# A change to a kernel

A Trainium2 kernel in raw Bass. Each change is traced through the code before it is run; then its result is given, and at the end why.

## The inputs

From the reference program:

~~~python
D_MODEL = 1024
BATCH = 1
SEQ = 512
DEPTH = 1
D_MIX = D_MODEL
HEAD_DIM = 64
RWKV_WIDTH = D_MIX // 2
SB_WIDTH = D_MIX - RWKV_WIDTH
RWKV_HEADS = RWKV_WIDTH // HEAD_DIM
SB_HEADS = SB_WIDTH // HEAD_DIM
DECAY_LORA = 64
ICLR_LORA = 64
SHIFT_COLS = 3 * RWKV_WIDTH + DECAY_LORA + ICLR_LORA
RWKV_COLS = SHIFT_COLS + RWKV_WIDTH
SB_COLS = 4 * SB_WIDTH
IN_COLS = RWKV_COLS + SB_COLS
Q_BLOCK = 128
NORM_EPS = 1e-6
GN_EPS = 64e-5
N_MIXERS = 4
CHUNK = 64
CONV_K = 5
PLE_DIM = 256
GDN_QK_HEADS = 8
GDN_V_HEADS = 16
GDN_HEAD_DIM = 128
GDN_KEY_WIDTH = GDN_QK_HEADS * GDN_HEAD_DIM
GDN_VAL_WIDTH = GDN_V_HEADS * GDN_HEAD_DIM
GDN_CONV_CH = 2 * GDN_KEY_WIDTH + GDN_VAL_WIDTH
GDN_IN = GDN_CONV_CH + GDN_VAL_WIDTH + 4 * GDN_V_HEADS
M2_D_INNER = 2 * D_MODEL
M2_HEAD_DIM = 64
M2_HEADS = M2_D_INNER // M2_HEAD_DIM
M2_GROUPS = 4
M2_HEADS_PER_GROUP = M2_HEADS // M2_GROUPS
M2_STATE = 128
M2_CONV_CH = M2_D_INNER + 2 * M2_GROUPS * M2_STATE
HG_EXPAND = 128
GLA_HEADS = 4
def setup_inputs(seed=0):
    out = dict(first_inputs(seed))
    for name, value in second_inputs(seed + 1).items():
        if name != "x":
            out[name + "_2"] = value
    return out
def setup_inputs(seed=0):
    import zlib
    import numpy as np
    out = dict(_drawn_inputs(seed))
    spreads = {}
    factors = {'decay_w2': 3.48,
     'k_k': 6.434,
     'k_a': 4.229,
     'rwkv_ln_w': 4.797,
     'rwkv_ln_b': 7.968,
     'sb_norm_g': 4.571,
     'gdn_norm_w_2': 5.218,
     'moe_b_group_2': 140.477,
     'moe_b_router_2': 18.805}
    for name, (base, spread) in spreads.items():
        noise = np.random.default_rng([zlib.crc32(name.encode()), seed]).standard_normal(out[name].shape)
        drawn = base * np.exp(spread * noise) if base else spread * noise
        out[name] = jnp.asarray(drawn.astype(out[name].dtype))
    for name, factor in factors.items():
        out[name] = (out[name] * factor).astype(out[name].dtype)
    return out
~~~

## The kernel

This version passes the check below. Parts that the changes do not touch are left out, as marked.

~~~python
from contextlib import ExitStack
import math
import numpy as np
import concourse.bass as bass
from concourse import mybir
F32 = mybir.dt.float32
BF16 = mybir.dt.bfloat16
U8 = mybir.dt.uint8
U32 = mybir.dt.uint32
I32 = mybir.dt.int32
ALU = mybir.AluOpType
ACT = mybir.ActivationFunctionType
X_AXIS = mybir.AxisListType.X
P = 128
SEQ, D = 512, 1024
NT = SEQ // P
ND = D // P
# ... lines 18 to 29 left out
NEXP, NGRP, EPG, HID = 32, 4, 8, 256
PLE = 256
# ... lines 32 to 40 left out
    def step(self, name=None):
        self.k += 1
        if name is not None:
            self.names[name] = self.k
        n, self.owed = 1 + self.owed, 0
        return self.sem, self.unit * n
# ... lines 47 to 57 left out
    def at(self, name, i=None):
        if "steps" in self.names or "per iteration" in self.names:
            return self.sem, self.value(self.names[name], i)
        return self.sem, self.value(self.names.get(name, 1), i)
    def last(self):
        return self.sem, self.value(self.k, self.i)
    def end(self, i=None):
        if i is None:
            return self.sem, self.unit * self.names.get("steps", 1)
        return self.sem, (i + 2) * (self.unit * (self.per or 1))
# ... lines 68 to 75 left out
def bcast(ap, n):
    return ap.unsqueeze(2).to_broadcast([ap.shape[0], ap.shape[1], n])
def repeat(ap, n):
    return ap.unsqueeze(1).to_broadcast([ap.shape[0], n, ap.shape[1]])
def build(nc, a, out, book):
# ... lines 81 to 91 left out
    ident = sb("ident", [P, P])
    ones = sb("ones", [P, P])
# ... lines 94 to 96 left out
    LT = sb("LT", [P, P])
# ... lines 98 to 106 left out
    arena = sb("arena", [P, 20480])
    mask_by, mask_of = sb("mask_by", [P, P], BF16), sb("mask_of", [P, P], BF16)
    ps = ctx.enter_context(nc.psum_tensor("ps", [P, 8, 512], F32))
    FIXED, FSLOTS = 4, P // 2
    FIXED_GROUPS = ((0, 32, 0), (32, 32, 0), (64, 32, 1), (96, 32, 1))
    GROUPS = ((0, 32, 0), (32, 32, 0), (64, 32, 0), (96, 32, 1))
    BIG = (NEXP - FIXED) // 2
    SMALL = NEXP - BIG
    MAXT = max((2 * SEQ + BIG * 95) // 96, (2 * SEQ * SMALL // NEXP + SMALL * 31) // 32)
    MAXIT = (MAXT + 1) // 2
    NTAB = 2 * MAXIT + 2
# ... lines 118 to 120 left out
    cut = [0]
    def take(*shape):
        n = math.prod(shape)
        ap = arena[:, cut[0]:cut[0] + n]
        cut[0] += n
        assert cut[0] <= arena.shape[1], cut[0]
        if len(shape) == 2:
            return ap.rearrange("p (a b) -> p a b", a=shape[0])
        if len(shape) == 3:
            return ap.rearrange("p (a b c) -> p a b c", a=shape[0], b=shape[1])
        if len(shape) == 4:
            return ap.rearrange("p (a b c d) -> p a b c d", a=shape[0], b=shape[1], c=shape[2])
        return ap
# ... lines 134 to 149 left out
    cut[0] = 7172
# ... lines 151 to 155 left out
    gate = sb("gate", [P, D])
# ... lines 157 to 173 left out
        for q, (c0, n) in enumerate(PIECES):
# ... lines 175 to 180 left out
        for name, at, n in PARAMS:
# ... lines 182 to 207 left out
        def link(ins, name=None):
            ins.then_inc(*su_pool.step(name))
            pool.wait_ge(*su_pool.last())
# ... lines 211 to 283 left out
        def link(ins, name=None):
            ins.then_inc(*su_dve.step(name))
            dve.wait_ge(*su_dve.last())
# ... lines 287 to 315 left out
        link(dve.scalar_tensor_tensor(out=gs, in0=modc[:, 8:16], scalar=1.0, in1=par[:, PAR_G:PAR_G + 8],
                                      op0=ALU.add, op1=ALU.mult), "scales")
# ... lines 318 to 325 left out
    cut[0] = 0
# ... lines 327 to 356 left out
    HALF = (slice(0, HD), slice(HD, P))
    QUARTER = [slice(r * QB, r * QB + QB) for r in range(4)]
    WID = [SEQ - j * P for j in range(NT)]
    OFF = (0, 512, 1024, 896)
# ... lines 361 to 408 left out
        for j, c0 in enumerate(wq_cols):
# ... lines 410 to 693 left out
        def link(ins, name=None):
            ins.then_inc(*S.step(name))
            act.wait_ge(*S.last())
        after(act, SETUP[:2])
        S = lo_act
# ... lines 699 to 714 left out
        S = rw_act
# ... lines 716 to 723 left out
            def weights(h):
                act.wait_ge(*rw_pe.at(f"sb R {h}", n))
                act.activation(wt[:, h, :], ZP[h], ACT.Exp).then_inc(*rw_act.step(f"sb weights {h}"))
# ... lines 727 to 817 left out
        def link(ins, name=None):
            ins.then_inc(*S.step(name))
            pool.wait_ge(*S.last())
        after(pool, SETUP)
        S = lo_pool
# ... lines 823 to 834 left out
        S = rw_pool
# ... lines 836 to 854 left out
        def link(ins, name=None):
            ins.then_inc(*S.step(name))
            dve.wait_ge(*S.last())
# ... lines 858 to 860 left out
        S = lo_dve
# ... lines 862 to 864 left out
        link(dve.scalar_tensor_tensor(out=lora, in0=lora, scalar=mu, in1=loraraw[:, 1:SEQ + 1], op0=ALU.mult, op1=ALU.add))
# ... lines 866 to 876 left out
        S = rw_dve
# ... lines 878 to 1000 left out
    cut[0] = 0
# ... lines 1002 to 1064 left out
        def link(ins, name=None):
            ins.then_inc(*o1_dve.step(name))
            dve.wait_ge(*o1_dve.last())
# ... lines 1068 to 1088 left out
    cut[0] = 0
# ... lines 1090 to 1130 left out
    gate_rows = nc.dram_tensor("gate_rows", (HD, SEQ), F32, kind="Internal").ap()
# ... lines 1132 to 1137 left out
    last = Stage(steps("last_head_products"), steps("last_head_vector"), steps("last_head_scalar"),
                 ago=Stage(loop.pe, loop.dve, loop.act, LOOPS - 1))
# ... lines 1140 to 1156 left out
    def _(sp):
        sp.wait_ge(*o1_pe.at("y 3 1"))
        qkv_cols = ((0, 0, P), (P, D, P), (2 * P, 2 * D, 2 * P))
        for dst, c0, each in qkv_cols:
# ... lines 1161 to 1169 left out
        for d in range(2):
            rows = gate_rows.flatten().rearrange("(a n) -> a n", a=1)[:, 48 * d * SEQ:(48 * d + 2) * SEQ]
            sp.dma_start(XD[:, 2 * d:2 * d + 2, :].rearrange("p b t -> p (b t)"), rows.to_broadcast([P, 2 * SEQ])).then_inc(gr_in.sem, 16)
        sp.wait_ge(*first.pe.at("projected"))
        for dst, c0, each in qkv_cols:
# ... lines 1175 to 1177 left out
        def gate_sums_in(n):
            for d in range(2):
                at = slice((48 * d + 2 * n) * SEQ, (48 * d + 2 * n + 2) * SEQ) if isinstance(n, int) else bass.ds(n * 2 * SEQ + 48 * SEQ * d, 2 * SEQ)
                rows = gate_rows.flatten().rearrange("(a n) -> a n", a=1)[:, at]
# ... lines 1182 to 1200 left out
    def _(pe):
# ... lines 1202 to 1329 left out
        def levels(s, scan):
            for lv in range(1, LEVELS):
                top, joined = lv == LEVELS - 1, lv == LEVELS - 2
                for st in range(3):
                    if st < 2:
# ... lines 1335 to 1340 left out
                        if top:
                            for m in (0, 2, 1, 3, 4, 6, 5, 7):
                                to, of = HALF if m % 4 < 2 else HALF[::-1]
# ... lines 1344 to 1476 left out
        def link(ins, S, name=None):
            ins.then_inc(*S.step(name))
            act.wait_ge(*S.last())
        after(act, OUT1)
        S = ab_act
# ... lines 1482 to 1689 left out
    def _(dve):
        def link(ins, S, name=None):
            ins.then_inc(*S.step(name))
            dve.wait_ge(*S.last())
        after(dve, OUT1)
        S = ab_dve
# ... lines 1696 to 1713 left out
        def gate_sums():
            dve.wait_ge(*ab_pe.at("sums"))
            sums = ps[:, 1, 0:256].rearrange("p (t c) -> p t c", t=NT)
            link(dve.tensor_copy(pre[:, 3, :, :], sums[:, :, 0:32]), S)
            link(dve.tensor_copy(pre[:, 6, :, :], sums[:, :, 32:64]), S)
            link(dve.tensor_tensor(pre[:, 5, :, :], pre[:, 6, :, :], pre[:, 3, :, :], ALU.subtract), S, "sums")
# ... lines 1720 to 1725 left out
        def taps_of(s):
            if s.ago:
                dve.wait_ge(*s.dve.last())
            src = tapsof.rearrange("p n w j -> p n (w j)")[:, next_head(s, 1), :].rearrange("p a c -> p (a c)")
            link(dve.tensor_scalar(taps.rearrange("p w j -> p (w j)"), src, 1.0, None, ALU.mult), s.dve, "taps")
        def columns(s):
            two = next_head(s, 2)
            src = pre[:, 0:3, :, :].rearrange("p q t (d h) -> p (q t d) h", d=2)[:, :, two]
            link(dve.tensor_scalar(pcg[:, 0:3, :, :].rearrange("p q t (d e) -> p (q t d) e", d=2), src, 1.0, None, ALU.mult), s.dve, "columns")
        def scan_columns(s, scan):
            if scan:
                dve.wait_ge(*s.act.at(f"qS {NT - 1}", s.i))
            src = pre[:, 3:7, :, :].rearrange("p q t (d h) -> p (q t d) h", d=2)[:, :, next_head(s, 2)]
            dve.tensor_scalar(pcg[:, 3:7, :, :].rearrange("p q t (d e) -> p (q t d) e", d=2), src, 1.0, None, ALU.mult)\
               .then_inc(*s.dve.step("scan columns"))
        def convolve(s, j):
            raw = ps[:, 6 + PLACE[j] % 2, :]
            dve.wait_ge(*s.act.at(f"centre {j}", s.i))
            for w in (1, 3, 0, 4):
                off = w - TAPS // 2
                to = slice(max(0, -off), SEQ - max(0, off))
                of = slice(max(0, off), SEQ - max(0, -off))
# ... lines 1748 to 1980 left out
    cut[0] = 0
    sets = [take(6 * ND * HID), W[:].rearrange("p h n -> p (h n)")]
    lng, lnb = take(2, D), take(2, D)
# ... lines 1984 to 1987 left out
    rb = take(NGRP + NEXP)
    lg = take(NT, NGRP + NEXP)
    desc = take(EPG)
    ohg, gex, geq = take(NT, NGRP), take(NT, NGRP), take(NT, NGRP)
    prod = take(NT * NGRP, EPG)
    e8, e8b, eq8, oh1, oh2 = [take(NT, EPG) for _ in range(5)]
# ... lines 1994 to 2020 stand in the diff
    wpp = hTall[:, 0:2 * D].rearrange("p (k n) -> p k n", k=2)
    pT = hTall[:, 2 * D:3 * D].rearrange("p (k t) -> p k t", k=2)
    idxu = sb("idxu", [P, NTAB], U32)
    idxf = sb("idxf", [P, 2], U32)
    etab = sb("etab", [1, 2 * NTAB], I32)
    nit = sb("nit", [1, 1], I32)
# ... lines 2027 to 2029 left out
    yd = nc.dram_tensor("expert_rows", (2 * SEQ, D), F32, kind="Internal").ap()
    ring = [sets[1][:, 4096 * s:4096 * s + 4096].rearrange("p (k n) -> p k n", k=4) for s in range(3)]
    w_out2 = a["gdn_w_out_2"][0].rearrange("(k p) n -> p k n", p=P)
    o2_pe, o2_dve, o2_act, o2_pool = steps("out2_products"), steps("out2_vector"), steps("out2_scalar"), steps("out2_pool")
    o2_in = [sem(f"out2_weights_in{s}") for s in range(3)]
    ln_in, rt_in, x2_out, p_in = sem("layernorm_in"), sem("router_in"), sem("x2_rows_out"), sem("p_in")
    KW = ND * HID
    KINDS = ("gate", "up", "down")
    fixed_in = [[sem(f"fixed_{n}_in{b}") for b in range(2)] for n in KINDS]
# ... lines 2039 to 2046 stand in the diff
        t, h = bank // 2, bank % 2
        for k in range(lo, hi):
            pe.matmul(ps[:, bank, :], yT[:, k, t * P:(t + 1) * P], ring[0][:, k, 512 * h:512 * h + 512], start=(k == 0), stop=False)
    def layernorm(dve, act_steps, S, t, which, name, eps, halves):
        def link(ins, n=None):
            ins.then_inc(*S.step(n))
            dve.wait_ge(*S.last())
# ... lines 2054 to 2059 left out
        link(dve.scalar_tensor_tensor(out=xtok[:, t, :], in0=xtok[:, t, :], scalar=mv[:, t, 0:1], in1=lng[:, which, :],
                                      op0=ALU.subtract, op1=ALU.mult))
        dve.wait_ge(*act_steps.at(f"{name} rstd {t}"))
        link(dve.scalar_tensor_tensor(out=xtok[:, t, :], in0=xtok[:, t, :], scalar=lrs[:, t:t + 1], in1=lnb[:, which, :],
                                      op0=ALU.mult, op1=ALU.add), f"{name} {t}")
# ... lines 2065 to 2067 left out
        act.wait_ge(*S.last())
        act.activation(lrs[:, t:t + 1], lrs[:, t:t + 1], ACT.Exp, scale=-0.5).then_inc(*S.step(f"{name} rstd {t}"))
    @runs("sync")
# ... lines 2071 to 2077 stand in the diff
                sp.dma_start(x2d[k * SEQ + t * P:k * SEQ + (t + 1) * P, :], xtok[:, t, :]).then_inc(x2_out, 16)
        sp.wait_ge(*loop.pe.at("projected", LOOPS - 1))
        for c in range(4):
# ... lines 2081 to 2085 left out
            if c == 3:
                sp.wait_ge(*o2_pe.at("y 0"))
            sp.dma_start(ring[c % 3], w_out2[:, 4 * c:4 * c + 4, :]).then_inc(o2_in[c % 3], 16)
        for w in range(2):
            for dst, name in ((lng, "ln_g_2"), (lnb, "ln_b_2")):
                sp.dma_start(dst[:, w, :], flat(name)[:, w * D:(w + 1) * D].to_broadcast([P, D])).then_inc(ln_in, 16)
        for dst, name, c0, n in ((wr, "moe_w_group_2", 0, NGRP), (wr, "moe_w_router_2", NGRP, NEXP)):
# ... lines 2093 to 2100 stand in the diff
        sp.wait_ge(*o2_pe.at("y 2"))
        fixed_load(1, 2)
        for t in range(NT - 1):
            keep_rows(t)
        sp.wait_ge(*o2_pe.at(f"h {NT - 1}"))
# ... lines 2106 to 2112 stand in the diff
            pe.wait_ge(*o2_dve.at(f"x2 {t}"))
            for k in range(ND):
                mm = pe.transpose(ps[:, 2 * t + k // 4, P * (k % 4):P * (k % 4) + P], xtok[:, t, k * P:(k + 1) * P], ident[:])
            mm.then_inc(*o2_pe.step(f"x^T {t}"))
        def logits(t):
            pe.wait_ge(*o2_act.at(f"hT {t}"))
            for k in range(ND):
                mm = pe.matmul(ps[:, 0, NL * t:NL * t + NL], hT[:, k, t * P:(t + 1) * P], wr[:, k, :], start=(k == 0), stop=(k == ND - 1))
            return mm
        NL = NGRP + NEXP
        after(pe, GDN)
        for c in range(4):
            pe.wait_ge(o2_in[c % 3], 16 * (c // 3 + 1))
            for t in range(NT):
                if c == 3 and t == NT - 1:
                    turn_x2(0)
                for h in range(2):
# ... lines 2130 to 2135 left out
                    if c == 3:
                        mm.then_inc(*o2_pe.step(f"h {t}" if h else f"half {t}"))
            if c < 3:
                mm.then_inc(*o2_pe.step(f"y {c}"))
# ... lines 2140 to 2163 stand in the diff
            act.wait_ge(*o2_pe.at(f"x^T {t}"))
            act.activation(hT[:, :, t * P:(t + 1) * P], ps[:, 2 * t:2 * t + 2, :].rearrange("p b (k c) -> p (b k) c", k=4), ACT.Copy)\
               .then_inc(*o2_act.step(f"hT {t}"))
        after(act, GDN)
        rsqrt_of(act, o2_dve, o2_act, 0, "x2")
        rsqrt_of(act, o2_dve, o2_act, 1, "x2")
        keep_xT(0)
        rsqrt_of(act, o2_dve, o2_act, 2, "x2")
        keep_xT(1)
# ... lines 2173 to 2180 stand in the diff
        act.activation(dd, dd, ACT.Exp).then_inc(*o2_act.step("exp experts"))
        o2_act.close()
    @runs("gpsimd")
    def _(pool):
        after(pool, GDN)
        for j in range(EPG):
# ... lines 2187 to 2193 stand in the diff
        pool.wait_ge(*o2_pe.at(f"h {NT - 1}"))
        pool.memset(xg, 0.0).then_inc(*o2_pool.step("token rows zeroed"))
        o2_pool.close()
    ex = {e: steps(f"experts_{n}") for e, n in (("pe", "products"), ("dve", "vector"), ("act", "scalar"), ("pool", "pool"))}
    ex0 = {e: steps(f"fixed_tiles_{n}") for e, n in (("pe", "products"), ("dve", "vector"), ("act", "scalar"), ("pool", "pool"))}
    ex_w = [[steps(f"experts_{n}_in{b}", 16) for b in range(2)] for n in KINDS]
    ex_g = [sem(f"experts_tokens_in{b}") for b in range(2)]
    ex_y = [sem(f"experts_rows_out{b}") for b in range(2)]
# ... lines 2202 to 2205 left out
    def clamp(dve, b, i):
        S = of_tile("dve", i)
        dve.wait_ge(*of_tile("pe", i).at(f"gate {b}", i))
# ... lines 2209 to 2212 left out
        S = of_tile("dve", i)
# ... lines 2214 to 2219 left out
        S = of_tile("dve", i)
# ... lines 2221 to 2226 left out
    def _(dve):
        def link(ins, name=None):
            ins.then_inc(*o2_dve.step(name))
            dve.wait_ge(*o2_dve.last())
        def first_max(onehot, x, m, eq, n):
            link(dve.tensor_reduce(m, x, X_AXIS, ALU.max))
            link(dve.tensor_tensor(eq, x, bcast(m, n), ALU.is_equal))
            link(dve.tensor_tensor(eq, eq, repeat(desc[:, 0:n], NT), ALU.mult))
            link(dve.tensor_reduce(wa, eq, X_AXIS, ALU.max))
            link(dve.tensor_tensor(onehot, eq, bcast(wa, n), ALU.is_equal))
        after(dve, GDN)
        dve.wait_ge(ln_in, 64)
        for t in range(NT):
            def add_mixed(h):
                hs = slice(512 * h, 512 * h + 512)
                dve.wait_ge(*o2_pe.at(f"h {t}" if h else f"half {t}"))
                link(dve.scalar_tensor_tensor(out=xtok[:, t, hs], in0=xtok[:, t, hs], scalar=ALPHA, in1=ps[:, 2 * t + h, :],
                                              op0=ALU.mult, op1=ALU.add))
            layernorm(dve, o2_act, o2_dve, t, 0, "x2", LN_EPS, add_mixed)
        dve.wait_ge(*o2_pe.at("logits"))
        dve.wait_ge(rt_in, 64)
# ... lines 2248 to 2314 stand in the diff
        link(dve.tensor_tensor(picked, pick8, repeat(code, 2 * NT), ALU.mult))
        link(dve.tensor_reduce(st_, picked, X_AXIS, ALU.add))
        link(dve.tensor_scalar(ia, st_, 1024.0, None, ALU.is_ge))
# ... lines 2318 to 2326 stand in the diff
        link(dve.tensor_tensor(qk_, qk_, fac8, ALU.mult))
        link(dve.tensor_tensor(pk_, rd, qk_, ALU.subtract))
        link(dve.tensor_scalar(ia, ia, -96.0, 96.0, ALU.mult, ALU.add))
        link(dve.tensor_tensor(pk_, pk_, ia, ALU.add))
        link(dve.tensor_tensor(Ak, repeat(iota, 2 * NT), bcast(pk_, P), ALU.is_equal))
        link(dve.tensor_tensor(Bk, repeat(iota[:, 0:NTAB], 2 * NT), bcast(st_, NTAB), ALU.is_equal))
        link(dve.tensor_tensor(Bk, Bk, bcast(tok8, NTAB), ALU.mult), "rows")
# ... lines 2334 to 2336 left out
        dve.wait_ge(*ex0["pe"].at("indices"))
        link(dve.tensor_scalar(idxu[:], ps[:, 7, 0:NTAB], float(NOROW), None, ALU.add), "tokens")
        dve.wait_ge(*o2_act.at("exp groups"))
        link(dve.tensor_reduce(gsum4, gex, X_AXIS, ALU.add))
        dve.wait_ge(*o2_act.at("exp experts"))
# ... lines 2342 to 2351 left out
        n_it = iterations(dve)
        S = ex["dve"]
# ... lines 2354 to 2366 left out
    def _(sp):
# ... lines 2368 to 2370 left out
        n_it = iterations(sp)
        for s in loads:
            s.credit(sp)
        with sp.Fori(0, n_it) as i:
            for s in loads:
                s.begin(i)
# ... lines 2377 to 2383 stand in the diff
            for s in loads:
                s.close()
    @runs("gpsimd")
    def _(pool):
        def column(dst, src, S):
            pool.tensor_tensor(spare2[:, 0:1], ones[:, 0:1], ones[:, 0:1], ALU.mult).then_inc(*S.step())
            pool.tensor_copy(icol[:, dst:dst + 1], src).then_inc(*S.step())
            pool.wait_ge(*S.last())
            pool.tensor_tensor(spare2[:, 1:2], ones[:, 0:1], ones[:, 0:1], ALU.mult).then_inc(*S.step())
        def gather(b, src, S, then):
            column(b, src, S)
# ... lines 2395 to 2402 stand in the diff
        S = ex0["pool"]
        pool.wait_ge(*o2_dve.at("fixed tokens"))
        pool.wait_ge(x2_out, 32 * NT)
        gather(0, idxf[:, 0:1], S, (fixed_g[0], 16))
        gather(1, idxf[:, 1:2], S, (fixed_g[1], 16))
        pool.wait_ge(*o2_dve.at("tokens"))
        pool.wait_ge(fixed_g[0], 16)
        pool.wait_ge(*ex0["pe"].at("first xg^T"))
        gather(0, idxu[:, 0:1], S, (ex_g[0], 16))
        pool.wait_ge(fixed_g[1], 16)
# ... lines 2413 to 2420 stand in the diff
        S.credit(pool)
        with pool.Fori(0, n_it) as i:
            S.begin(i)
            for b in range(2):
                pool.wait_ge(*ex["pe"].at(f"xg^T {b}", i if b else i - 1))
# ... lines 2426 to 2434 stand in the diff
        def turn(b):
# ... lines 2436 to 2445 stand in the diff
            for f in range(2):
                mm = pe.transpose(ps[:, 4, f * P:(f + 1) * P], gh[:, b, :].rearrange("p (c f) -> p f c", f=2)[:, f, :], ident[:])
            return mm
        def down(b, groups):
# ... lines 2450 to 2456 left out
        S = ex0["pe"]
        pe.wait_ge(fixed_g[0], 16)
        turn(0).then_inc(*S.step("first xg^T"))
        for b in range(2):
            o = 1 - b
# ... lines 2462 to 2468 stand in the diff
                    mm = pe.matmul(ps[:, 7, 0:NTAB], Ak[:, j, :], Bk[:, j, :], start=(j == 0), stop=(j == 2 * NT - 1))
                mm.then_inc(*S.step("indices"))
                pe.wait_ge(fixed_g[1], 16)
# ... lines 2472 to 2474 left out
            pe.wait_ge(*ex0["dve"].at(f"hidden {b}"))
            turn_hidden(b).then_inc(*S.step(f"h^T {b}"))
            pe.wait_ge(*ex0["act"].at(f"h^T {b}"))
            pe.wait_ge(fixed_in[2][b], 32)
            if b:
                pe.wait_ge(*ex0["dve"].at("y 0"))
            down(b, FIXED_GROUPS).then_inc(*S.step(f"down {b}"))
        S.close()
        o2_pe.close()
        n_it = iterations(pe)
        S = ex["pe"]
# ... lines 2486 to 2505 left out
    def _(act):
# ... lines 2507 to 2526 left out
        n_it = iterations(act)
        S = ex["act"]
# ... lines 2529 to 2533 left out
    yg = yTall.rearrange("p (t k d) -> p t k d", t=NT, k=2)
    co_in = [[sem(f"combine_in{t}_{k}") for k in range(2)] for t in range(NT)]
# ... lines 2536 to 2539 left out
    fin_pe, fin_dve, fin_act = steps("last_products"), steps("last_vector"), steps("last_scalar")
    co_pool = steps("combine_pool")
# ... lines 2542 to 2544 left out
    def _(pool):
        n_it = iterations(pool)
        for e in ("pe", "dve", "act"):
            pool.wait_ge(*ex[e].end(n_it - 1))
        for b in range(2):
            pool.wait_ge(ex_g[b], 16 * n_it + 16)
            pool.wait_ge(ex_y[b], 16 * n_it + 16)
        pool.tensor_tensor(spare2[:, 2:3], ones[:, 0:1], ones[:, 0:1], ALU.mult).then_inc(*co_pool.step("rows out"))
        co_pool.close()
# ... lines 2554 to 2565 stand in the diff
        sp.wait_ge(stores, 16 * len(PARTS))
# ... lines 2567 to 2575 stand in the diff
                for k in range(2):
                    mm = pe.matmul(ps[:, 2 * t + h, :], pT[:, k, t * P:(t + 1) * P], wpp[:, k, 512 * h:512 * h + 512], start=(k == 0),
                                   stop=(k == 1))
            mm.then_inc(*fin_pe.step(f"proj {t}"))
        def turn_x(t):
            pe.wait_ge(*fin_dve.at(f"x3 {t}"))
            pe.wait_ge(*fin_act.at(f"xT {t - 1}" if t else f"proj {NT - 1}"))
            for k in range(ND):
                mm = pe.transpose(ps[:, 6 + k // 4, P * (k % 4):P * (k % 4) + P], xtok[:, t, k * P:(k + 1) * P], ident[:])
            mm.then_inc(*fin_pe.step(f"x^T {t}"))
        turn_x(0)
        pe.wait_ge(fin_in, 16)
        for t in range(NT):
# ... lines 2589 to 2592 left out
            for h in range(2):
# ... lines 2594 to 2596 left out
                mm.then_inc(*fin_pe.step(f"gate {t}" if h else f"half {t}"))
                if h == 0 and t < NT - 1:
                    turn_x(t + 1)
        fin_pe.close()
    @runs("scalar")
    def _(act):
        def link(ins, name=None):
            ins.then_inc(*fin_act.step(name))
# ... lines 2605 to 2614 stand in the diff
               .then_inc(*fin_act.step(f"xT {t}"))
        def sigmoid_x(t, c0, n):
# ... lines 2617 to 2626 left out
        for t, c0, n in PARTS:
# ... lines 2628 to 2632 left out
    def _(dve):
        def link(ins, name=None):
            ins.then_inc(*fin_dve.step(name))
            dve.wait_ge(*fin_dve.last())
# ... lines 2637 to 2648 left out
        n_it = iterations(dve)
# ... lines 2650 to 2684 left out
def compose(nc, names, shapes, dtypes):
    args = {n: nc.dram_tensor(f"in_{n}_dram", s, d, kind="ExternalInput").ap() for n, s, d in zip(names, shapes, dtypes)}
    return args, nc.dram_tensor("out_0_dram", (1, SEQ, D), F32, kind="ExternalOutput").ap()
# ... lines 2688 to 2707 left out
~~~

## The check

Each version is built for the chip and then run in the instruction-level simulator with its race detector on. The run must end, and the outputs must be finite and agree with the reference within bounds. A version can fail by a data race, a semaphore race, a deadlock, NaN or inf, wrong values, a read of memory that it has not written, or a refusal by the build. The simulator fills memory that was never written with NaN and refuses most reads of bytes that still belong to an earlier tile.

## Change 1, to the kernel above

~~~diff
--- before.py
+++ after.py
@@ -1994,27 +1994,25 @@
     gmax, gsum4, v1, v2, dd, wa, wb = [take(NT) for _ in range(7)]
     pick = take(2, NT, NEXP)
     both = take(NT, NEXP)
-    sums = take(NT + 1, NEXP)
     cnt, starts, held_by, key, pos, big, code = [take(NEXP) for _ in range(7)]
     iota = take(P)
     tok8 = take(2 * NT)
     rk, rd, lim, st_, qk_, pk_, ia, fac8, r3, neg = [take(2 * NT) for _ in range(10)]
-    etf = take(2 * NTAB)
-    tmp1 = take(MAXIT)
+    nf = take(1)
     cm, tiles2, ends2, starts2 = [take(2, NEXP) for _ in range(4)]
     picked = take(2 * NT, NEXP)
     rows_b = take(2 * NT, FIXED)
-    shared_at = cut[0]
+    pkf, rkf = take(2 * NT, FIXED), take(2 * NT)
+    cmpd, keyc = take(NEXP), take(1)
+    cmpt, etf, pidx = take(2, NEXP), take(2), take(1)
     gh = take(2, HID)
     hgT = take(2, 2, P)
-    ptok = arena[:, shared_at:shared_at + NT * PLE].rearrange("p (t c) -> p t c", t=NT)
+    ptok = lng[:, 0, :].rearrange("p (t c) -> p t c", t=NT)
     yTall = yT[:].rearrange("p k t -> p (k t)")
     hTall = hT[:].rearrange("p k t -> p (k t)")
     xg = yTall[:, 0:2 * D].rearrange("p (b d) -> p b d", b=2)
     xgT = yTall[:, 2 * D:4 * D].rearrange("p (b k t) -> p b k t", b=2, k=ND)
     yrow = yTall[:, 4 * D:6 * D].rearrange("p (b d) -> p b d", b=2)
-    cmp32 = yTall[:, 4 * D:4 * D + NEXP * NEXP].rearrange("p (a b) -> p a b", a=NEXP)
-    cmpt = yTall[:, 4 * D:4 * D + 2 * NTAB * NEXP].rearrange("p (a b) -> p a b", b=NEXP)
     Ak = yTall[:, 6 * D:7 * D].rearrange("p (j r) -> p j r", j=2 * NT)
     Bk = yTall[:, 7 * D:7 * D + 2 * NT * NTAB].rearrange("p (j n) -> p j n", j=2 * NT)
     rows_a = yTall[:, 7 * D + 512:8 * D].rearrange("p (j r) -> p j r", j=2 * NT)
@@ -2039,8 +2037,10 @@
     fin_p_in = sem("last_projection_in")
     def piece(b, j, lane):
         return sets[b][:, KW * (2 * j + lane):KW * (2 * j + lane) + KW]
-    def weights(b, j, lane):
-        return piece(b, j, lane).rearrange("p (k n) -> p k n", k=(ND, ND, 2)[j])
+    def fixed_piece(b, j, lane):
+        return hTall[:, KW * lane:KW * lane + KW] if (b, j) == (0, 0) else piece(b, j, lane)
+    def weights(b, j, lane, of=piece):
+        return of(b, j, lane).rearrange("p (k n) -> p k n", k=(ND, ND, 2)[j])
     def expert_rows(name, e):
         return a[name][0].rearrange("g e (p k) n -> (g e) p (k n)", p=P)[bass.ds(e, 1)].rearrange("a p n -> p (a n)")
     def first_part(pe, bank, lo, hi):
@@ -2071,7 +2071,7 @@
     def _(sp):
         def fixed_load(b, j):
             for lane in range(2):
-                sp.dma_start(piece(b, j, lane), expert_rows(f"moe_w_{KINDS[j]}_2", 2 * b + lane)).then_inc(fixed_in[j][b], 16)
+                sp.dma_start(fixed_piece(b, j, lane), expert_rows(f"moe_w_{KINDS[j]}_2", 2 * b + lane)).then_inc(fixed_in[j][b], 16)
         def keep_rows(t):
             sp.wait_ge(*o2_dve.at(f"x2 {t}"))
             for k in range(2):
@@ -2093,8 +2093,7 @@
             sp.dma_start(dst[:, :, c0:c0 + n], a[name][0].rearrange("(k p) n -> p k n", p=P)).then_inc(rt_in, 16)
         for name, c0, n in (("moe_b_group_2", 0, NGRP), ("moe_b_router_2", NGRP, NEXP)):
             sp.dma_start(rb[:, c0:c0 + n], flat(name).to_broadcast([P, n])).then_inc(rt_in, 16)
-        sp.dma_start(ptok, a["p_2"][0, 0].rearrange("(t p) c -> p t c", p=P)).then_inc(p_in, 16)
-        for j in range(3):
+        for j in range(1, 3):
             fixed_load(0, j)
         sp.wait_ge(*o2_pe.at("y 1"))
         fixed_load(1, 1)
@@ -2106,7 +2105,8 @@
         fixed_load(1, 0)
         keep_rows(NT - 1)
         sp.wait_ge(*o2_pe.at("logits"))
-        sp.dma_start(wpp, a["pe_w_proj_2"][0].rearrange("(k p) n -> p k n", p=P)).then_inc(fin_p_in, 16)
+        fixed_load(0, 0)
+        sp.dma_start(ptok, a["p_2"][0, 0].rearrange("(t p) c -> p t c", p=P)).then_inc(p_in, 16)
     @runs("tensor")
     def _(pe):
         def turn_x2(t):
@@ -2140,24 +2140,28 @@
         turn_x2(1)
         turn_x2(2)
         pe.wait_ge(rt_in, 64)
-        for t in range(NT - 1):
-            logits(t)
+        logits(0)
+        logits(1)
         turn_x2(NT - 1)
+        logits(2)
         logits(NT - 1).then_inc(*o2_pe.step("logits"))
-        pe.wait_ge(p_in, 16)
+        pe.wait_ge(*o2_dve.at("picks"))
+        for t in range(NT):
+            pe.matmul(ps[:, 7, (t + 1) * NEXP:(NT + 1) * NEXP].rearrange("p (n e) -> p n e", e=NEXP), ones[:], repeat(both[:, t, :], NT - t),
+                      start=(t == 0), stop=False, skip_group_check=True)
+        pe.matmul(ps[:, 7, 0:NT * NEXP], LT[:], both.rearrange("p t e -> p (t e)"), start=False, stop=True, skip_group_check=True)\
+          .then_inc(*o2_pe.step("ranks"))
         for k in range(2):
-            for t in range(NT):
-                mm = pe.transpose(ps[:, 4 + k, t * P:(t + 1) * P], ptok[:, t, k * P:(k + 1) * P], ident[:])
-        mm.then_inc(*o2_pe.step("p^T"))
-        pe.wait_ge(*o2_dve.at("picks"))
-        pe.matmul(ps[:, 7, 0:NT * NEXP], LT[:], both.rearrange("p t e -> p (t e)"), start=True, stop=False)
-        pe.wait_ge(*o2_dve.at("sums"))
-        pe.matmul(ps[:, 7, 0:NT * NEXP], ones[:], sums[:, 0:NT, :].rearrange("p t e -> p (t e)"), start=False, stop=True)
-        pe.matmul(ps[:, 7, NT * NEXP:(NT + 1) * NEXP], ones[:], sums[:, NT, :], start=True, stop=True).then_inc(*o2_pe.step("ranks"))
-        pe.wait_ge(*o2_dve.at("fixed rows"))
-        for j in range(2 * NT):
-            mm = pe.matmul(ps[0:FSLOTS, 6, 0:FIXED], rows_a[:, j, :], rows_b[:, j, :], start=(j == 0), stop=(j == 2 * NT - 1))
+            pe.wait_ge(*o2_dve.at(f"fixed rows {k}"))
+            for j in range(NT * k, NT * k + NT):
+                mm = pe.matmul(ps[0:FSLOTS, 6, 0:FIXED], rows_a[:, j, :], rows_b[:, j, :], start=(j == 0), stop=(j == 2 * NT - 1))
         mm.then_inc(*o2_pe.step("fixed indices"))
+        pe.wait_ge(*o2_dve.at("compared"))
+        pe.matmul(ps[:, 5, 0:NEXP], ones[0:NEXP, :], cmpd[0:NEXP, :], start=True, stop=True).then_inc(*o2_pe.step("order"))
+        pe.wait_ge(*o2_dve.at("table ends"))
+        for lane in range(2):
+            mm = pe.matmul(ps[0:1, 4, NTAB * lane:NTAB * lane + NTAB], etf[:, lane:lane + 1], ident[:, 0:NTAB], start=True, stop=True)
+        mm.then_inc(*o2_pe.step("table"))
     @runs("scalar")
     def _(act):
         def keep_xT(t):
@@ -2173,8 +2177,6 @@
         keep_xT(2)
         rsqrt_of(act, o2_dve, o2_act, 3, "x2")
         keep_xT(3)
-        act.wait_ge(*o2_pe.at("p^T"))
-        act.activation(pT, ps[:, 4:6, :], ACT.Copy).then_inc(*o2_act.step("p^T"))
         act.wait_ge(*o2_dve.at("shifted groups"))
         act.activation(gex, gex, ACT.Exp).then_inc(*o2_act.step("exp groups"))
         act.wait_ge(*o2_dve.at("v2 - v1"))
@@ -2187,7 +2189,7 @@
             pool.memset(desc[:, j:j + 1], float(EPG - j)).then_inc(*o2_pool.step())
         pool.iota(iota, [[1, P]], base=0, channel_multiplier=0, allow_small_or_imprecise_dtypes=True).then_inc(*o2_pool.step())
         pool.iota(tok8, [[P, 2 * NT]], base=-NOROW, channel_multiplier=1, allow_small_or_imprecise_dtypes=True).then_inc(*o2_pool.step())
-        pool.memset(sums[:, 0, :], 0.0).then_inc(*o2_pool.step())
+        pool.iota(pidx, [[0, 1]], base=0, channel_multiplier=1, allow_small_or_imprecise_dtypes=True).then_inc(*o2_pool.step())
         pool.memset(held_by, 0.0).then_inc(*o2_pool.step())
         pool.wait_ge(*o2_pool.last())
         pool.memset(held_by[:, 0:FIXED], float(FSLOTS)).then_inc(*o2_pool.step("constants"))
@@ -2248,67 +2250,81 @@
         dve.wait_ge(*o2_pool.at("constants"))
         link(dve.tensor_tensor(lg, ps[:, 0, 0:NT * (NGRP + NEXP)].rearrange("p (t c) -> p t c", t=NT), repeat(rb, NT), ALU.add))
         gl, el = lg[:, :, 0:NGRP], lg[:, :, NGRP:NGRP + NEXP]
-        first_max(ohg, gl, gmax, geq, NGRP)
-        link(dve.tensor_tensor(gex, gl, bcast(gmax, NGRP), ALU.subtract), "shifted groups")
-        for t in range(NT):
-            dve.tensor_tensor(prod[:, NGRP * t:NGRP * t + NGRP, :], el[:, t, :].rearrange("p (g j) -> p g j", g=NGRP),
-                              bcast(ohg[:, t, :], EPG), ALU.mult).then_inc(*o2_dve.step())
-        dve.wait_ge(*o2_dve.last())
+        def by_group(ap):
+            return ap.rearrange("p t (g j) -> p t g j", g=NGRP)
+        def over_experts(ap):
+            return ap.unsqueeze(3).to_broadcast([P, NT, NGRP, EPG])
+        def over_groups(ap):
+            return ap.unsqueeze(2).to_broadcast([P, NT, NGRP, EPG])
+        ROUND = 2.0 ** 23
+        def nearest(out, x):
+            link(dve.tensor_scalar(out, x, ROUND, ROUND, ALU.add, ALU.subtract))
+        link(dve.tensor_reduce(gmax, gl, X_AXIS, ALU.max))
+        link(dve.tensor_tensor(gex, gl, bcast(gmax, NGRP), ALU.subtract))
+        link(dve.scalar_tensor_tensor(out=geq, in0=gex, scalar=0.0, in1=repeat(desc[:, 0:NGRP], NT), op0=ALU.is_equal, op1=ALU.mult),
+             "shifted groups")
+        link(dve.tensor_reduce(wa, geq, X_AXIS, ALU.max))
+        link(dve.tensor_tensor(ohg, geq, bcast(wa, NGRP), ALU.is_equal))
+        link(dve.tensor_tensor(prod.rearrange("p (t g) j -> p t g j", t=NT), by_group(el), over_experts(ohg), ALU.mult))
         link(dve.tensor_reduce(e8, prod.rearrange("p (t g) j -> p t j g", t=NT), X_AXIS, ALU.add))
         first_max(oh1, e8, v1, eq8, EPG)
         link(dve.scalar_tensor_tensor(out=e8b, in0=oh1, scalar=-1e30, in1=e8, op0=ALU.mult, op1=ALU.add))
         first_max(oh2, e8b, v2, eq8, EPG)
+        link(dve.tensor_tensor(e8b, oh1, oh2, ALU.add))
+        link(dve.tensor_tensor(by_group(both), over_experts(ohg), over_groups(e8b), ALU.mult), "picks")
         for k, oh in ((0, oh1), (1, oh2)):
-            for t in range(NT):
-                dve.tensor_tensor(pick[:, k, t, :].rearrange("p (g j) -> p g j", g=NGRP), bcast(ohg[:, t, :], EPG),
-                                  repeat(oh[:, t, :], NGRP), ALU.mult).then_inc(*o2_dve.step())
+            dve.tensor_tensor(by_group(pick[:, k, :, :]), over_experts(ohg), over_groups(oh), ALU.mult).then_inc(*o2_dve.step())
         dve.wait_ge(*o2_dve.last())
-        link(dve.tensor_tensor(both, pick[:, 0, :, :], pick[:, 1, :, :], ALU.add), "picks")
-        for t in range(NT):
-            link(dve.tensor_tensor(sums[:, t + 1, :], sums[:, t, :], both[:, t, :], ALU.add), "sums")
         pick8 = pick.rearrange("p k t e -> p (k t) e")
         link(dve.tensor_tensor(rows_b, pick8[:, :, 0:FIXED], bcast(tok8, FIXED), ALU.mult))
         link(dve.tensor_tensor(dd, v2, v1, ALU.subtract), "v2 - v1")
+        ranks = ps[:, 7, 0:NT * NEXP].rearrange("p (t e) -> p t e", t=NT)
         dve.wait_ge(*o2_pe.at("ranks"))
         for k in range(2):
-            dve.tensor_tensor(picked[:, NT * k:NT * k + NT, :], pick[:, k, :, :],
-                              ps[:, 7, 0:NT * NEXP].rearrange("p (t e) -> p t e", t=NT), ALU.mult).then_inc(*o2_dve.step())
+            dve.tensor_tensor(pkf[:, NT * k:NT * k + NT, :], pick[:, k, :, 0:FIXED], ranks[:, :, 0:FIXED], ALU.mult).then_inc(*o2_dve.step())
         dve.wait_ge(*o2_dve.last())
-        link(dve.tensor_reduce(rk, picked, X_AXIS, ALU.add))
-        link(dve.tensor_tensor(rows_a, repeat(iota[:, 0:FSLOTS], 2 * NT), bcast(rk, FSLOTS), ALU.is_equal), "fixed rows")
+        link(dve.tensor_reduce(rkf, pkf, X_AXIS, ALU.add))
+        for k in range(2):
+            js = slice(NT * k, NT * k + NT)
+            dve.tensor_tensor(rows_a[:, js, :], repeat(iota[:, 0:FSLOTS], NT), bcast(rkf[:, js], FSLOTS), ALU.is_equal)\
+               .then_inc(*o2_dve.step(f"fixed rows {k}"))
         link(dve.tensor_tensor(cnt, ps[:, 7, NT * NEXP:(NT + 1) * NEXP], held_by, ALU.subtract))
         link(dve.tensor_scalar(cnt, cnt, 0.0, None, ALU.max))
         link(dve.scalar_tensor_tensor(out=key, in0=cnt, scalar=float(NEXP), in1=iota[:, 0:NEXP], op0=ALU.mult, op1=ALU.subtract))
-        link(dve.tensor_tensor(cmp32, repeat(key, NEXP), bcast(key, NEXP), ALU.is_gt))
+        link(dve.tensor_tensor(cmpd[0:NEXP, :], key[0:NEXP, :], ident[0:NEXP, 0:NEXP], ALU.mult))
+        link(dve.tensor_reduce(keyc[0:NEXP, :], cmpd[0:NEXP, :], X_AXIS, ALU.add))
+        link(dve.tensor_scalar(cmpd[0:NEXP, :], key[0:NEXP, :], keyc[0:NEXP, 0:1], None, ALU.is_lt), "compared")
         dve.wait_ge(*o2_pe.at("fixed indices"))
         for lane in range(2):
             dve.tensor_scalar(idxf[FSLOTS * lane:FSLOTS * lane + FSLOTS, :], ps[0:FSLOTS, 6, lane:FIXED:2], float(NOROW), None, ALU.add)\
                .then_inc(*o2_dve.step("fixed tokens"))
-        link(dve.tensor_reduce(pos, cmp32, X_AXIS, ALU.add))
-        link(dve.tensor_scalar(big, pos, float(BIG), None, ALU.is_lt))
-        link(dve.tensor_tensor(cm[:, 0, :], big, cnt, ALU.mult))
+        place = ps[:, 5, 0:NEXP]
+        dve.wait_ge(*o2_pe.at("order"))
+        link(dve.scalar_tensor_tensor(out=cm[:, 0, :], in0=place, scalar=float(BIG), in1=cnt, op0=ALU.is_lt, op1=ALU.mult))
         link(dve.tensor_tensor(cm[:, 1, :], cnt, cm[:, 0, :], ALU.subtract))
-        link(dve.tensor_scalar(cm[:, 1, :], cm[:, 1, :], 3.0, None, ALU.mult))
-        link(dve.tensor_scalar(tiles2, cm, 0.0, None, ALU.is_gt))
-        for j in range(1, 6):
-            link(dve.scalar_tensor_tensor(out=tiles2, in0=cm, scalar=float(96 * j), in1=tiles2, op0=ALU.is_gt, op1=ALU.add))
+        for L, m in ((0, 96), (1, 32)):
+            dve.tensor_scalar(tiles2[:, L, :], cm[:, L, :], (m - 1) / 2, 1.0 / m, ALU.add, ALU.mult).then_inc(*o2_dve.step())
+        dve.wait_ge(*o2_dve.last())
+        nearest(tiles2, tiles2)
         for L in range(2):
-            link(dve.tensor_tensor_scan(ends2[:, L, :], ones[:, 0:NEXP], tiles2[:, L, :], 0.0, ALU.mult, ALU.add))
-        link(dve.tensor_tensor(etf[0:1, 0:1], ends2[0:1, 0, NEXP - 1:NEXP], ends2[0:1, 1, NEXP - 1:NEXP], ALU.max))
-        link(dve.tensor_scalar(tmp1[0:1, 0:MAXIT], iota[0:1, 0:MAXIT], 2.0, etf[0:1, 0:1], ALU.mult, ALU.is_lt))
-        link(dve.tensor_reduce(etf[0:1, 0:1], tmp1[0:1, 0:MAXIT], X_AXIS, ALU.add))
-        link(dve.tensor_copy(nit[:], etf[0:1, 0:1]))
-        for L in range(2):
-            dve.tensor_tensor(cmpt[0:1, L * NTAB:(L + 1) * NTAB, :], bcast(iota[0:1, 0:NTAB], NEXP), repeat(ends2[0:1, L, :], NTAB), ALU.is_ge)\
-               .then_inc(*o2_dve.step())
+            dve.tensor_tensor_scan(ends2[:, L, :], ones[:, 0:NEXP], tiles2[:, L, :], 0.0, ALU.mult, ALU.add).then_inc(*o2_dve.step())
         dve.wait_ge(*o2_dve.last())
-        link(dve.tensor_reduce(etf[0:1, :], cmpt[0:1, :, :], X_AXIS, ALU.add))
-        link(dve.tensor_scalar(etab[:], etf[0:1, :], float(NEXP - 1), None, ALU.min), "tables")
+        link(dve.tensor_scalar(cmpt, ends2, pidx[:, 0:1], None, ALU.is_le))
+        link(dve.tensor_reduce(etf, cmpt, X_AXIS, ALU.add), "table ends")
+        link(dve.tensor_tensor(nf[0:1, :], ends2[0:1, 0, NEXP - 1:NEXP], ends2[0:1, 1, NEXP - 1:NEXP], ALU.max))
+        link(dve.tensor_scalar(nf[0:1, :], nf[0:1, :], 0.5, 0.25, ALU.mult, ALU.add))
+        nearest(nit[:], nf[0:1, :])
+        dve.wait_ge(*o2_pe.at("table"))
+        link(dve.tensor_scalar(etab[:], ps[0:1, 4, 0:2 * NTAB], float(NEXP - 1), None, ALU.min), "tables")
+        link(dve.tensor_scalar(big, place, float(BIG), None, ALU.is_lt))
         link(dve.tensor_tensor(starts2, ends2, tiles2, ALU.subtract))
-        link(dve.tensor_tensor(starts, starts2[:, 0, :], starts2[:, 1, :], ALU.subtract))
+        link(dve.scalar_tensor_tensor(out=starts, in0=starts2[:, 0, :], scalar=1024.0, in1=starts2[:, 1, :], op0=ALU.add, op1=ALU.subtract))
         link(dve.tensor_tensor(starts, starts, big, ALU.mult))
-        link(dve.tensor_tensor(starts, starts, starts2[:, 1, :], ALU.add))
-        link(dve.scalar_tensor_tensor(out=code, in0=big, scalar=1024.0, in1=starts, op0=ALU.mult, op1=ALU.add))
+        link(dve.tensor_tensor(code, starts, starts2[:, 1, :], ALU.add))
+        for k in range(2):
+            dve.tensor_tensor(picked[:, NT * k:NT * k + NT, :], pick[:, k, :, :], ranks, ALU.mult).then_inc(*o2_dve.step())
+        dve.wait_ge(*o2_dve.last())
+        link(dve.tensor_reduce(rk, picked, X_AXIS, ALU.add))
         link(dve.tensor_reduce(lim, pick8[:, :, 0:FIXED], X_AXIS, ALU.add))
         link(dve.scalar_tensor_tensor(out=rd, in0=lim, scalar=-float(FSLOTS), in1=rk, op0=ALU.mult, op1=ALU.add))
         link(dve.tensor_scalar(neg, rd, 0.0, -4096.0, ALU.is_lt, ALU.mult))
@@ -2318,9 +2334,8 @@
         link(dve.scalar_tensor_tensor(out=st_, in0=ia, scalar=-1024.0, in1=st_, op0=ALU.mult, op1=ALU.add))
         link(dve.tensor_scalar(fac8, ia, -2.0, 3.0, ALU.mult, ALU.add))
         link(dve.tensor_tensor(r3, rd, fac8, ALU.mult))
-        link(dve.tensor_scalar(qk_, r3, 96.0, None, ALU.is_ge))
-        for j in range(2, 6):
-            link(dve.scalar_tensor_tensor(out=qk_, in0=r3, scalar=float(96 * j), in1=qk_, op0=ALU.is_ge, op1=ALU.add))
+        link(dve.tensor_scalar(qk_, r3, -95.0 / 2, 1.0 / 96, ALU.add, ALU.mult))
+        nearest(qk_, qk_)
         link(dve.tensor_tensor(st_, st_, qk_, ALU.add))
         link(dve.tensor_tensor(st_, st_, neg, ALU.add))
         link(dve.tensor_scalar(fac8, ia, 64.0, 32.0, ALU.mult, ALU.add))
@@ -2377,7 +2392,8 @@
             for b in range(2):
                 e = [expert(2 * i + b, lane) for lane in range(2)]
                 for j in range(3):
-                    sp.wait_ge(*ex0["pe"].at(f"{KINDS[j]} {b}"))
+                    if (b, j) != (0, 0):
+                        sp.wait_ge(*ex0["pe"].at(f"{KINDS[j]} {b}"))
                     sp.wait_ge(*ex["pe"].at(f"{KINDS[j]} {b}", i - 1))
                     for lane in range(2):
                         sp.dma_start(piece(b, j, lane), expert_rows(f"moe_w_{KINDS[j]}_2", e[lane])).then_inc(*ex_w[j][b].step("in"))
@@ -2395,8 +2411,9 @@
             pool.indirect_dma_start(out=xg[:, b, :], out_offset=None, in_=x2d,
                                     in_offset=bass.IndirectOffsetOnAxis(ap=icol[:, b:b + 1], axis=0),
                                     bounds_check=2 * SEQ - 1, oob_is_err=False).then_inc(*then)
-        def scatter(b, src, S, then):
+        def scatter(b, src, S, made, then):
             column(2 + b, src, S)
+            pool.wait_ge(*made)
             pool.indirect_dma_start(out=yd, out_offset=bass.IndirectOffsetOnAxis(ap=icol[:, 2 + b:3 + b], axis=0),
                                     in_=yrow[:, b, :], in_offset=None,
                                     bounds_check=2 * SEQ - 1, oob_is_err=False).then_inc(*then)
@@ -2413,8 +2430,7 @@
         pool.wait_ge(*ex0["pe"].at("xg^T 1"))
         gather(1, idxu[:, 1:2], S, (ex_g[1], 16))
         for b in range(2):
-            pool.wait_ge(*ex0["dve"].at(f"y {b}"))
-            scatter(b, idxf[:, b:b + 1], S, (ex_y[b], 16))
+            scatter(b, idxf[:, b:b + 1], S, ex0["dve"].at(f"y {b}"), (ex_y[b], 16))
         S.close()
         n_it = iterations(pool)
         S = ex["pool"]
@@ -2426,9 +2442,8 @@
                 pool.wait_ge(*ex0["pe"].end())
                 pool.wait_ge(*S.last())
                 gather(b, idxu[:, bass.ds(2 * i + 2 + b, 1)], S, (ex_g[b], 16))
-                pool.wait_ge(*ex["dve"].at(f"y {b}", i))
                 pool.wait_ge(ex_y[b], 16 * (i + 1))
-                scatter(b, idxu[:, bass.ds(2 * i + b, 1)], S, (ex_y[b], 16))
+                scatter(b, idxu[:, bass.ds(2 * i + b, 1)], S, ex["dve"].at(f"y {b}", i), (ex_y[b], 16))
             S.close()
     @runs("tensor")
     def _(pe):
@@ -2436,10 +2451,10 @@
             for k in range(ND):
                 mm = pe.transpose(ps[:, k // 4, P * (k % 4):P * (k % 4) + P], xg[:, b, :].rearrange("p (c k) -> p k c", k=ND)[:, k, :], ident[:])
             return mm
-        def projection(b, j, groups):
+        def projection(b, j, groups, of=piece):
             for k in range(ND):
                 for c0, m, lane in groups:
-                    mm = pe.matmul(ps[c0:c0 + m, 2 + j, 0:HID], xgT[:, b, k, c0:c0 + m], weights(b, j, lane)[:, k, :], start=(k == 0),
+                    mm = pe.matmul(ps[c0:c0 + m, 2 + j, 0:HID], xgT[:, b, k, c0:c0 + m], weights(b, j, lane, of)[:, k, :], start=(k == 0),
                                    stop=(k == ND - 1))
             return mm
         def turn_hidden(b):
@@ -2462,7 +2477,7 @@
             pe.wait_ge(*ex0["act"].at("xg^T 1" if b else "first xg^T"))
             for j in range(2):
                 pe.wait_ge(fixed_in[j][b], 32)
-                projection(b, j, FIXED_GROUPS).then_inc(*S.step(f"{KINDS[j]} {b}"))
+                projection(b, j, FIXED_GROUPS, fixed_piece).then_inc(*S.step(f"{KINDS[j]} {b}"))
             if b == 0:
                 pe.wait_ge(*o2_dve.at("rows"))
                 for j in range(2 * NT):
@@ -2554,12 +2569,13 @@
     @runs("sync")
     def _(sp):
         n_it = iterations(sp)
+        sp.wait_ge(*ex0["pe"].at("gate 0"))
+        sp.dma_start(wpp, a["pe_w_proj_2"][0].rearrange("(k p) n -> p k n", p=P)).then_inc(fin_p_in, 16)
         sp.wait_ge(*ex["pe"].at("down 0", n_it - 1))
         sp.dma_start(wpg, a["pe_w_gate_2"][0].rearrange("(k p) n -> p k n", p=P)).then_inc(fin_in, 16)
         sp.wait_ge(*co_pool.at("rows out"))
         for t in range(NT):
-            for k in range(2):
-                sp.dma_start(yg[:, t, k, :], yd[k * SEQ + t * P:k * SEQ + (t + 1) * P, :]).then_inc(co_in[t][k], 16)
+            sp.dma_start(yg[:, t, 0, :], yd[t * P:(t + 1) * P, :]).then_inc(co_in[t][0], 16)
         for t, c0, n in PARTS:
             sp.wait_ge(*fin_dve.at(f"out {t} {c0}"))
             sp.dma_start(out[0, t * P:(t + 1) * P, c0:c0 + n], xtok[:, t, c0:c0 + n]).then_inc(stores, 16)
@@ -2567,9 +2583,14 @@
     @runs("tensor")
     def _(pe):
         n_it = iterations(pe)
+        pe.wait_ge(*ex["act"].end(n_it - 1))
+        pe.wait_ge(p_in, 16)
+        for k in range(2):
+            for t in range(NT):
+                mm = pe.transpose(ps[:, k, t * P:(t + 1) * P], ptok[:, t, k * P:(k + 1) * P], ident[:])
+        mm.then_inc(*fin_pe.step("p^T"))
         pe.wait_ge(*ex["dve"].end(n_it - 1))
-        pe.wait_ge(*ex["act"].end(n_it - 1))
-        pe.wait_ge(*o2_act.at("p^T"))
+        pe.wait_ge(*fin_act.at("p^T"))
         pe.wait_ge(fin_p_in, 16)
         for t in range(NT):
             for h in range(2):
@@ -2605,10 +2626,16 @@
             act.wait_ge(*fin_act.last())
         n_it = iterations(act)
         act.wait_ge(*ex["pe"].end(n_it - 1))
+        act.wait_ge(*fin_pe.at("p^T"))
+        act.activation(pT, ps[:, 0:2, :], ACT.Copy).then_inc(*fin_act.step("p^T"))
         for t in range(NT):
             act.wait_ge(*fin_pe.at(f"proj {t}"))
             act.activation(pproj[:, t, :].rearrange("p (h c) -> p h c", h=2), ps[:, 2 * t:2 * t + 2, :], ACT.Copy)\
                .then_inc(*fin_act.step(f"proj {t}"))
+            if t == 0:
+                act.wait_ge(*co_pool.at("rows out"))
+                for i in range(NT):
+                    act.dma_start(yg[:, i, 1, :], yd[SEQ + i * P:SEQ + (i + 1) * P, :]).then_inc(co_in[i][1], 16)
         def keep_x(t):
             act.wait_ge(*fin_pe.at(f"x^T {t}"))
             act.activation(xT[:, t, :, :].rearrange("p k c -> p (k c)").rearrange("p (h c) -> p h c", h=2), ps[:, 6:8, :], ACT.Copy)\
~~~

### Trace

1. The diff, in order.
- Arena: `sums`, `tmp1`, `shared_at` and the long `etf` go. `nf`, `pkf`, `rkf`, `cmpd`, `keyc`, a small `cmpt`, a two-column `etf` and `pidx` come. `ptok` moves to `lng[:, 0, :]`, and `cmp32` leaves `yTall`.
- `fixed_piece` puts the gate weights of pair 0 in `hTall`.
- sync: `fixed_load(0, 0)` and `ptok` are issued after "logits", and `wpp` later.
- tensor: ranks in bank 7 are formed by broadcast matmuls. The fixed indices wait in two halves. "order" (bank 5) and "table" (bank 4) are new.
- scalar and gpsimd: the early p^T goes, and `pidx` iota replaces a memset.
- vector: routing is rewritten with `nearest`.
- Expert loop: one wait is skipped for (0, 0), and scatter waits for its rows after the index copy.
- Tail: p^T in banks 0 and 1, and half of the `yg` loads issued from the scalar engine.

2. Space. BIG = 14 and SMALL = 18. MAXT = max(2354 // 96 = 24, 1134 // 32 = 35) = 35, MAXIT = 18 and NTAB = 38. Removed columns: 160 + 76 + 18 = 254. Added: 1 + 32 + 8 + 32 + 1 + 64 + 2 + 1 = 141. The arena cut shrinks. `ptok` needs 4·256 = 1024 columns, exactly `lng[:, 0, :]`.

3. Does `ptok` overwrite layer-norm gains still in use? The x2 layernorm uses `which` 0 for all t. The ptok load follows `sp.wait_ge(*o2_pe.at("logits"))`, and logits(3) follows hT 3, x^T 3 and "x2 3". Those reads are over.

4. `hTall` reuse. KW = 2048, so lanes 0 and 1 fill all 4096 columns. Their load waits for "logits", after the last read of hT. `wpp` goes to columns 0:2048 after `ex0["pe"].at("gate 0")`, which increments on the last matmul reading both lanes; the Trainium skill on TensorE says matmuls complete in program order. pT (columns 2048:3072) is written after the expert loop. With piece (0, 0) not read by the fixed tiles, skipping the ex0 wait in the loop loses nothing.

5. Bank 7 ranks. t = 0 writes columns 32:160 with start=True, clearing the bank's bits; t = 1 writes 64:160, t = 2 96:160, t = 3 128:160, all adding. LT writes 0:128 with start=False: columns 0:32 have clear bits and are overwritten, while 32:128 add. The PSUM page states both behaviours. Block t holds the earlier tiles' totals plus its own prefix; block 4 holds the total. Correct.

6. Waits among the engines. PE: picks, ranks, fixed rows 0 and 1, fixed indices, compared, order, table ends, table. DVE gives "compared" before waiting for "fixed indices", and "table ends" before waiting for "table". No cycle. `place` in bank 5 and `ranks` in bank 7 are read before "rows"; the index matmuls into bank 7 wait for "rows", and hidden-layer transposes wait for later DVE steps.

7. Order and table values. `cmpd[p, e]` is key[e] < key[p], with the diagonal reduced to `keyc`; the ones matmul over 32 partitions counts larger keys, as `pos` did. `etf[p, L]` counts ends ≤ p, and the identity moves it to partition 0. Both agree with the removed forms.

8. `nearest(out, x)` computes x + 2^23, then − 2^23, in fp32. Tile counts for m = 96: c = 0 gives 47.5/96 = 0.4948, to 0; c = 1 gives 0.5052, to 1; c = 96 gives 1.4948, to 1; c = 97 gives 1.5052, to 2. For `nf`, n = 5 gives 2.75, to 3; n = 6 gives 3.25, to 3. At or above 2^23 the fp32 spacing is 1, so these positive arguments round correctly.

9. Can an argument be negative? `link(dve.tensor_scalar(qk_, r3, -95.0 / 2, 1.0 / 96, ALU.add, ALU.mult))` followed by `nearest(qk_, qk_)`. For r3 = 0 the argument is −47.5/96 = −0.4948. Just below 2^23 the fp32 spacing is 0.5. The sum 8388607.5052 lies between 8388607.5 and 8388608, and is 0.0052 from the former. It becomes 8388607.5, and the subtraction leaves −0.5 instead of 0. For r3 = 23 the argument is −0.2552, again −0.5; r3 = 24 gives −0.2448, which rounds to 0.

10. Does anything repair −0.5? `st_` gets `qk_` added, then `neg`, which is 0 for rd ≥ 0. `Bk` is `is_equal` of integer iota against `st_`, so a start minus 0.5 matches no column. Rows with rd 0 to 23 of a 96-row expert (factor 1) and rd 0 to 7 of a 32-row expert (factor 3, r3 ≤ 21) vanish from the table. Negative rd is harmless because `neg` = −4096 discards those entries anyway.

11. Are there such rows? The fixed tiles hold at most 4·64 = 256 of 1024 assignments, so at least 768 remain, and every expert with a remainder has an rd = 0 row. This happens on every input.

12. Consequence. The missing entries leave idle slots at NOROW, which gather and scatter skip through the bounds check. `yd` is an Internal DRAM tensor; its printed writers are the two scatter forms only. The lost rows are never written, yet the tail reads all of `yd` into `yg` for the combine. Never-written memory holds NaN, so the tail's loads of `yd` read NaN. An initialisation of `yd` in lines left out would make it finite wrong values instead; no printed line does so.

13. Remaining places. scatter's `column` rewrites `icol` after `ex_y` in the loop, so the earlier scatter has finished. p^T writes banks 0 and 1 after the scalar engine's end, and proj waits for fin_act "p^T" before reusing them. The DVE readers of the loop's banks are partly left out. The scalar-issued `yg` loads wait for "rows out" and use their own semaphores `co_in[i][1]`. No printed line shows a race.

14. Weighing: the −0.5 from `nearest` is certain on every schedule and loses rows of every remaining expert. Unwritten `yd` rows are then read for the combine. The forecast is NaN, with finite wrong values or a reported unwritten read as the nearest alternatives.

Verdict before the run: it produces NaN or inf (chance of passing: 4 in 100).

### Result

The version produced NaN or inf.

~~~text
NonfiniteError: expert_rows has 129024 nan elements, 98.4375%
~~~

## Trying a fix

Steps 9 to 12 found it. `expert_rows` is `yd`; 129024 NaN elements are 126 rows of 1024, and 98.4375% makes the access one 128-row block. `ROUND = 2.0 ** 23` keeps −0.5, losing low `rd` rows. A repair of the constant needs fp32 spacing 1 on both sides.

~~~diff
--- before.py
+++ after.py
@@ -2257,5 +2257,5 @@
         def over_groups(ap):
             return ap.unsqueeze(2).to_broadcast([P, NT, NGRP, EPG])
-        ROUND = 2.0 ** 23
+        ROUND = 1.5 * 2.0 ** 23
         def nearest(out, x):
             link(dve.tensor_scalar(out, x, ROUND, ROUND, ALU.add, ALU.subtract))
~~~

12582912 is exact in fp32, and every sum stays between 2^23 and 2^24, where the spacing is 1. So −0.4948 becomes 0, and the positive tile counts and `nit` keep their values; no argument is a tie. No step count or space total changes. The risks are rounding of the first operation's result in some form other than fp32, and a tail race or wrong value that the NaN hid. Chance of passing: 84 in 100.

The patched version passed the check.

The pass confirms that the changed constant closes the fault, and that no tail race or wrong value stood behind the NaN in this run; it does not test other inputs, and the patched version was not run on a chip. The patch cures the fault and gives up no overlap and no part of the change.

## Why change 1 failed

The rule is fp32 spacing: it is 0.5 just below 2^23 and 1 from 2^23 to 2^24, so the added constant must keep every sum in the upper range, for negative arguments too. It is arithmetic; the Trainium skill on VectorE gives FP32 internal compute.

Before the change `qk_` was a count of `is_ge` compares, which is 0 for any `r3` below 96 and always whole.

A chip would lose the same rows and combine whatever the DRAM held (not run).

The trace in hindsight. The forecast was right. Step 9 decided it, step 10 turned it into lost table entries, and step 12 into unwritten rows read by the combine.

The result settles the doubt left in step 12: no line left out had made those rows finite. Step 13 left some bank readers open because their lines are left out. The failing run did not settle them; the patched version ran to the end with the race detector on and reported nothing there.

To carry over. When compares are replaced by rounding through adding and subtracting a large constant, compute the lowest argument: with 2^23 a negative one falls where the fp32 spacing is 0.5, so halves survive.
